# A change to a kernel

A Trainium2 kernel in Tile. Each change is traced through the code before it is run; then its result is given, and at the end why.

## The inputs

From the reference program:

~~~python
D_MODEL = 1024
BATCH = 1
SEQ = 1024
DEPTH = 1
GRID_W = 64
N_HEADS = 8
HEAD_DIM = 64
ATTN_W = N_HEADS * HEAD_DIM
NA_WIN_H = 8
NA_WIN_W = 16
SSM_W = 512
SSM_GROUP = 16
SSM_GROUPS = SSM_W // SSM_GROUP
SSM_STATE = 64
N_DIR = 2
DT_MIN = 1e-3
DT_MAX = 1e-1
LAMBDA_RE_MAX = -1e-4
N_BRANCH = 2
IN_COLS = 3 * ATTN_W + SSM_W + N_BRANCH * D_MODEL
D_FF = 2816
PLE_DIM = 256
RMS_EPS = 1e-6
kernel_name = "hybrid_natten_s5_macaron_block"
~~~

The reference program's inputs, by name, type and shape:

~~~text
x: float32 [1, 1024, 1024]
p: float32 [1, 1, 1024, 256]
ffn1_norm: float32 [1, 1024]
ffn1_w_gate: float32 [1, 1024, 2816]
ffn1_w_up: float32 [1, 1024, 2816]
ffn1_w_down: float32 [1, 2816, 1024]
mix_norm: float32 [1, 1024]
w_in: float32 [1, 1024, 4096]
na_rpb: float32 [1, 8, 15, 31]
ssm_lam_re: float32 [1, 2, 32, 64]
ssm_lam_im: float32 [1, 2, 32, 64]
ssm_log_dt: float32 [1, 2, 32]
ssm_b_re: float32 [1, 2, 32, 64, 16]
ssm_b_im: float32 [1, 2, 32, 64, 16]
ssm_c_re: float32 [1, 2, 32, 16, 64]
ssm_c_im: float32 [1, 2, 32, 16, 64]
ssm_d: float32 [1, 512]
ssm_glu_w: float32 [1, 512, 512]
ssm_glu_b: float32 [1, 512]
w_attn_out: float32 [1, 512, 1024]
w_ssm_out: float32 [1, 512, 1024]
w_out: float32 [1, 1024, 1024]
ffn2_norm: float32 [1, 1024]
ffn2_w_gate: float32 [1, 1024, 2816]
ffn2_w_up: float32 [1, 1024, 2816]
ffn2_w_down: float32 [1, 2816, 1024]
ple_norm: float32 [1, 1024]
ple_w_gate: float32 [1, 1024, 1024]
ple_w_proj: float32 [1, 256, 1024]
final_norm: float32 [1024]
~~~

## The kernel

This version passes the check below. Parts that the changes do not touch are left out, as marked.

~~~python
import math
from contextlib import ExitStack, nullcontext
import concourse.bass as bass
import concourse.tile as tile
from concourse import mybir
from concourse._compat import with_exitstack
F32 = mybir.dt.float32
F32R = mybir.dt.float32r
I32 = mybir.dt.int32
AF = mybir.ActivationFunctionType
ALU = mybir.AluOpType
PSUM = bass.MemoryType.PSUM
DRAM = bass.MemoryType.DRAM
P = 128
SEQ = 1024
HT = 512
NF = 22
NK = 8
NH = 8
GRID = 64
L = 8
NCH = SEQ // L
NPAIR = 16
NPD = 32
XP = 2 * (NCH + 1)
XR = NPAIR * XP
KC0 = (0, 8, 24, 40)
KNC = (24, 32, 32, 24)
# ... lines 29 to 34 left out
PRI = 300
@with_exitstack
def encoder_block(ctx, tc, I, out):
    nc = tc.nc
    V, A, G, T = nc.vector, nc.scalar, nc.gpsimd, nc.tensor
    sb = ctx.enter_context(tc.tile_pool(name="sb", bufs=1))
    ps = ctx.enter_context(tc.tile_pool(name="ps", bufs=8, space=PSUM))
    dr = ctx.enter_context(tc.tile_pool(name="dr", bufs=1, space=DRAM))
# ... lines 43 to 49 left out
    def tl(tag, bufs, shape, dt=F32, name=None):
        return sb.tile(shape, dt, tag=tag, bufs=bufs, name=name or tag)
    NX = 56
    def tx(name, dt=F32R):
        return tl("x", NX, [P, HT], dt, name)
    cur = {"hid": (sb, "x", NX)}
    def at(kind, shape, dt, name):
        pool, tag, bufs = cur[kind]
        return pool.tile(list(shape), dt, tag=tag, bufs=bufs, name=name)
    def tst(name="st"):
        return at("st", [P, 1024], F32, name)
    def tw(name, shape=(P, 1024), dt=F32R):
        return at("w", shape, dt, name)
    def thid(name, shape=(P, HT), dt=F32R):
        return at("hid", shape, dt, name)
    def tmp(name, shape=(P, HT), dt=F32):
        return at("tmp", shape, dt, name)
    def tmq(name, shape=(P, HT)):
        return at("tmp", shape, F32, name)
    def bank(name):
        return ps.tile([P, HT], F32, tag="ps", name=name)
    def dtile(name, shape):
        return dr.tile(list(shape), F32, name=name)
    gains = const("gains", [P, 5, NK])
    nc.scalar.dma_start(gains, I["gains"])
    V.tensor_scalar(gains, gains, -0.5, None, ALU.mult)
    ones = const("ones", [P, P])
    V.memset(ones, 1.0 / SEQ)
    eps = const("eps", [P, 2])
    dummy = eps[:, 1:2]
    eps = eps[:, 0:1]
    V.memset(eps, 1.0e-6)
    A.activation(dummy, eps, AF.Copy)
# ... lines 83 to 99 stand in the diff
    side = {"gen": None, "wait": 0}
    def start(gen):
        side["gen"], side["wait"] = gen, next(gen, None)
        if side["wait"] is None:
            side["gen"] = None
    def tick():
        if side["gen"] is None:
            return
        side["wait"] -= 1
        if side["wait"] <= 0:
            gen, side["gen"] = side["gen"], None
            w = next(gen, None)
            if w is not None:
                side["gen"], side["wait"] = gen, w
    def force():
        side["wait"] = 0
        tick()
    def drain():
        gen, side["gen"] = side["gen"], None
        if gen is not None:
            for _ in gen:
                pass
    def split(hi, lo, src, eng=V):
        A.copy(hi, src)
        return eng.tensor_tensor(lo, src, hi.bitcast(F32), ALU.subtract)
    def ksl(k):
        return slice(k * P, (k + 1) * P)
    def loadw2(src, eng=V):
        st = tst("wst")
        nc.sync.dma_start(st, src)
        hi, lo = tw("wh"), tw("wl")
        split(hi, lo, st, eng)
        return hi, lo
    def loadw(src, eng=V):
        hi, lo = loadw2(src, eng)
        return [(hi[:, ksl(k)], lo[:, ksl(k)]) for k in range(NK)]
    def loadh(src, st_kind="tmp", w_kind="w", eng=V):
        res = []
        for i in range(2):
            st = at(st_kind, [P, HT], F32, "wsh")
            nc.sync.dma_start(st, src[:, i * HT:(i + 1) * HT])
            hi, lo = at(w_kind, [P, HT], F32R, "whh"), at(w_kind, [P, HT], F32R, "whl")
            split(hi, lo, st, eng)
            res += [(hi[:, ksl(k)], lo[:, ksl(k)]) for k in range(4)]
        return res
    def mm3(o, w, x, first, last, more=False):
        (wh, wl), (xh, xl) = w, x
        T.matmul(o, lhsT=wh, rhs=xh, start=first, stop=False, skip_group_check=more)
        T.matmul(o, lhsT=wh, rhs=xl, start=False, stop=False, skip_group_check=more)
        T.matmul(o, lhsT=wl, rhs=xh, start=False, stop=last, skip_group_check=more)
    def hsl(t):
        return slice(t * HT, (t + 1) * HT)
    whole = {}
    def new_h():
        hb = whole["hb"] = tl("h", 1, [P, 2 * XR], F32, "hbuf")
        whole["h"] = hb[:, 0:2 * NK * HT].rearrange("p (j t c) -> p j t c", t=2, c=HT)
        return [[hb[:, (2 * j + t) * HT:(2 * j + t + 1) * HT] for t in range(2)] for j in range(NK)]
# ... lines 157 to 160 left out
        A.activation(r, m, AF.Abs_reciprocal_sqrt, bias=eps)
# ... lines 162 to 164 left out
    class Norm:
        def __init__(self, h, t, acc=None, rs=None):
            self.h, self.t, self.acc, self.rest, self.n = h, t, None, None, HT
# ... lines 168 to 176 left out
        def square(self, j, eng):
# ... lines 178 to 182 left out
            self.more.append(sq)
        def bring(self, j, last):
            if self.acc is None:
                self.acc = bank("ms")[:, 0:self.n]
            sq = tmq("sq", [P, self.n])
            A.activation(sq, self.h[j][self.t], AF.Square)
            T.matmul(self.acc, lhsT=ones, rhs=sq, start=self.rest is None, stop=last)
            self.rest = sq
        def stat(self, r=None, summed=False):
            if summed:
                m = self.acc
            else:
                m = bank("ms")[:, 0:self.n]
                sums = [self.acc] + self.more
                for i, sq in enumerate(sums):
                    T.matmul(m, lhsT=ones, rhs=sq, start=i == 0, stop=i == len(sums) - 1)
# ... lines 199 to 202 left out
        def apply(self, gi, res, every):
            for j in range(NK):
# ... lines 205 to 207 left out
                hi, lo = tx("xh"), tx("xl")
                split(hi, lo, xn)
                res.append((hi, lo))
                yield every
    def halves(h, gi, store=None):
# ... lines 213 to 223 left out
        def second(wait, every):
# ... lines 225 to 228 left out
        return xn, done, first, second
# ... lines 230 to 237 left out
    A7 = ("a12", "a11", "s1", "s2", "s4", "s3", "a22")
    ACC7 = "ZXYXYXX"
    NEW7 = (True, True, True, False, False, False, False)
    class Seven:
        def __init__(self, h, gi, up=None):
            self.h, self.gi, self.plain = h, gi, up is not None
            self.ops = {name: [] for name in ("a21",) + A7}
            self.last = []
            if self.plain:
                self.sq = [thid("sq", dt=F32) for _ in range(NK)]
                self.blk = [[None] * 4 for _ in range(2)]
                for n in (1, 3, 0, 2):
                    for g in range(2):
                        self.blk[g][n] = at("hid", [P, HT], F32, "wblk")
                self.acc, self.rs, self.q = ([up.tile([P, HT], F32, name=n + str(t)) for t in range(2)] for n in ("acc", "rs", "q"))
                self.xg = [[tw("xg", [P, HT], F32) for _ in range(NK)], [tmp("xg") for _ in range(NK)]]
                return
            self.blk = [[at("hid", [P, HT], F32, "wblk") for _ in range(4)] for _ in range(2)]
            self.lo = [tx("wl") for _ in range(4)]
            self.nn = [Norm(h, t, thid("acc", dt=F32), thid("rs", dt=F32)) for t in range(2)]
            self.a21 = [(tx("xh"), tx("xl")) for _ in range(4)]
# ... lines 259 to 264 left out
        def stat(self, t):
            m = bank("ms")
            T.matmul(m, lhsT=ones, rhs=self.acc[t], start=True, stop=True)
# ... lines 268 to 270 left out
        def early(self):
            yield 10
            self.stat(0)
            for j in range(NK):
                self.gain(j, 1)
            yield 2
            for j in range(NK):
                self.scale(j, 0)
            yield 6
            for j in range(NK):
                self.add(j, 1)
            yield 2
            for k in range(4):
                self.put("a12", self.h[4 + k][0])
# ... lines 285 to 287 left out
            for k in range(4):
                self.put("a11", self.h[k][0])
# ... lines 290 to 298 left out
        def put(self, name, src):
            hi, lo = self.a21[len(self.ops[name])] if name == "a21" else (tx("xh"), tx("xl"))
            if self.plain:
                split(hi, lo, src)
                self.ops[name].append((hi, lo))
# ... lines 304 to 316 left out
        def second(self, wait, every):
# ... lines 318 to 326 left out
        A.activation(blk[i], blk[i], AF.Copy, scale=-1.0)
        G.dma_start(blk[i], src, accum_op=ALU.add)
    def b_operand(blk, i, src=None):
        b11, b12, b21, b22 = blk
        if src is None and i in (2, 3, 6):
# ... lines 332 to 334 left out
        hi, lo = tw("wh", [P, HT]), tw("wl", [P, HT])
        mark["ins"] = split(hi, lo, (b21, b11, b11, b11, b22, b12, b11)[i]).ins
        if src is not None and i in (1, 2, 3):
# ... lines 338 to 343 left out
    class Ffn:
# ... lines 345 to 354 left out
        def load_first(self, n, c0=0, c1=HT):
# ... lines 356 to 370 left out
        def sums(self, every):
# ... lines 372 to 383 left out
            def s1(k):
                ss.append(tmp("s12"))
                V.tensor_tensor(ss[k], h[k][1], h[k + 4][1], ALU.add)
            def s3(k):
                V.tensor_tensor(h[k][1], h[k][0], h[k][1], ALU.subtract)
            def s2(k):
# ... lines 390 to 470 left out
        def load(self, item):
            if item[0] == "C":
                return
            if item[0] == "A":
                _, p, i, g = item
# ... lines 476 to 478 left out
            _, i, j = item
# ... lines 480 to 488 left out
        def prep(self, item):
            if item[0] == "C":
                _, c, g = item
# ... lines 492 to 499 left out
            if item[0] == "A":
                _, p, i, g = item
# ... lines 502 to 505 left out
            _, i, j = item
# ... lines 507 to 524 left out
        def run_plain(self, c):
            xg = self.seven.xg[int(c[0]) - 1]
            os_ = [bank(n + c) for n in "gu"]
# ... lines 528 to 540 left out
        def run_a(self, item):
            _, p, i, g = item
# ... lines 543 to 566 left out
        def run(self):
            items = [("C", c, g) for c in C4 for g in range(2)]
# ... lines 569 to 571 left out
            for n, item in enumerate(items):
# ... lines 573 to 596 left out
                _, i, j = item
# ... lines 598 to 636 left out
    def gen_params():
# ... lines 638 to 641 left out
        lr, li, ld = prm[:, 0], prm[:, 1], prm[:, 2]
# ... lines 643 to 669 left out
        s2, c2 = c32("s2"), c32("c2")
        yield 8
        A.activation(s2, y, AF.Sin, scale=0.5)
        A.activation(c2, y, AF.Sin, scale=0.5, bias=hpi)
# ... lines 674 to 676 left out
        V.scalar_tensor_tensor(sn, s2, 2.0, c2, ALU.mult, ALU.mult)
        V.tensor_scalar(cs, cm1, 1.0, None, ALU.add)
        pw = pools["g"].tile([P, (L + 1) * 2 * NPD], F32, tag="em", bufs=1, name="pw").rearrange("p (n r g) -> p n r g", r=2, g=NPD)
# ... lines 680 to 695 left out
        fr, fi = gconst("fr", [P, NPD]), gconst("fi", [P, NPD])
# ... lines 697 to 702 left out
        V.tensor_tensor(fi, fi, t1, ALU.subtract)
        V.tensor_tensor(fi, fi, den, ALU.mult)
        yield 2
        tq = tmp("tq", [P, 4, NPD])
        n = 1
        while n < L:
            a0, a1 = pw[:, 1:n + 1, 0], pw[:, 1:n + 1, 1]
            b0 = pw[:, n:n + 1, 0].broadcast_to([P, n, NPD])
            b1 = pw[:, n:n + 1, 1].broadcast_to([P, n, NPD])
            d0, d1 = pw[:, n + 1:2 * n + 1, 0], pw[:, n + 1:2 * n + 1, 1]
            tt = tq[:, 0:n]
            V.tensor_tensor(d0, a0, b0, ALU.mult)
            V.tensor_tensor(tt, a1, b1, ALU.mult)
            V.tensor_tensor(d0, d0, tt, ALU.subtract)
            V.tensor_tensor(d1, a0, b1, ALU.mult)
            V.tensor_tensor(tt, a1, b0, ALU.mult)
            V.tensor_tensor(d1, d1, tt, ALU.add)
            n *= 2
            yield 2
        pg = gconst("pg", [P, 2, NPD, L])
        pe = gconst("pe", [P, 2, NPD, L + 1])
        w0 = pw[:, 0:1, 0, 0:1]
        for ri in range(2):
            for d in range(2):
                for tab, m, up_ in ((pe, L + 1, d == 0), (pg, L, d == 1)):
                    src = bass.AP(tensor=w0.tensor, offset=w0.offset + ri * NPD + d + (0 if up_ else (m - 1) * 2 * NPD),
                                  ap=[list(w0.ap[0]), [2, NPAIR], [2 * NPD if up_ else -2 * NPD, m]])
                    G.tensor_copy(tab[:, ri, d::2], src)
        rho = const("rho", [P, 2, 2, NPD])
        for r in range(2):
            V.tensor_copy(rho[:, 0, r], pw[:, L, 0])
        V.tensor_copy(rho[:, 1, 0], pw[:, L, 1])
        V.tensor_scalar(rho[:, 1, 1], pw[:, L, 1], -1.0, None, ALU.mult)
        gen.update(fr=fr, fi=fi, pg=pg, pe=pe, rho=rho)
        dk = gconst("dk", [32, NPAIR])
# ... lines 738 to 740 left out
        gen.update(dk=dk, dm=dm)
    bcs = {}
    def load_bc(pr):
        if pr < NPAIR:
            bcs[pr] = pools["g"].tile([P, 6, 2, 16], F32, tag="bc", bufs=1, name="bc")
            nc.sync.dma_start(bcs[pr], I["ssm_bc"][pr])
    def gen_pair(pr):
        pd = slice(2 * pr, 2 * pr + 2)
        bc = bcs.pop(pr)
        bb = pools["g"].tile([P, 3, 2, 16], F32, tag="bb", bufs=1, name="bb")
        t16 = pools["g"].tile([P, 2, 2, 16], F32, tag="t16", bufs=1, name="t16")
# ... lines 752 to 758 left out
        gm = pools["g"].tile([P, 2, 2, L, 16], F32, tag="gm", bufs=1, name="gm")
        em = pools["g"].tile([P, 2, 2, L + 1, 16], F32, tag="em", bufs=1, name="em")
        tv = tmp("tv", [P, 2, 2, L, 16])
        tg = pools["g"].tile([P, 2, 2, L + 1, 16], F32, tag="tg", bufs=1, name="tg")
        def cmul(o, t, k, n, m, c0):
# ... lines 764 to 767 left out
            first, second = c0
            G.tensor_tensor(o, pb(0), ib(first), ALU.mult)
            G.tensor_tensor(t, pb(1), ib(second), ALU.mult)
            G.tensor_tensor(o, o, t, ALU.add)
        cmul(gm, tv, "pg", L, bb, (1, 0))
        cmul(em, tg, "pe", L + 1, bc, (0, 1))
        load_bc(pr + 1)
        for g in range(2):
            ev = em[g * 64:(g + 1) * 64].rearrange("p r d n o -> p r (d n o)")[:, :, 16:16 + 2 * P]
            nc.sync.dma_start(e_d[2 * pr + g].rearrange("(r p) c -> p r c", r=2)[:, :, P:3 * P], ev)
        bd = pools["g"].tile([P, 2, 2, 32], F32, tag="bd", bufs=1, name="bd")
# ... lines 779 to 781 left out
        return lambda: gen_pair_products(pr, gm, em, bd)
    def gen_pair_products(pr, gm, em, bd):
        tp = bank("tp")
        for d in range(2):
            for ri in range(2):
                T.transpose(tp[:, (2 * d + ri) * P:(2 * d + ri + 1) * P],
                            gm[:, ri, d].rearrange("p s i -> p (s i)"), ident)
        fm = tmp("fm")
        for d in range(2):
            A.copy(fm[:, d * 256:(d + 1) * 256].rearrange("p (g r q) -> p g r q", g=2, r=2),
                   tp[:, d * 256:(d + 1) * 256].rearrange("p (r g q) -> p g r q", g=2, r=2))
        nc.scalar.dma_start(f_d[pr], fm)
        kp = bank("kp")
        for d, (o, lag) in enumerate(((128, 0), (0, 1))):
            for ri in range(2):
                T.matmul(kp[0:32, o:o + P], lhsT=bd[:, ri, d],
                         rhs=em[:, ri, d, lag:lag + L].rearrange("p n o -> p (n o)"),
                         start=(ri == 0), stop=(ri == 1))
        ka = pools["g"].tile([32, 240], F32, tag="ka", bufs=1, name="ka")
        A.copy(ka[:, 0:128], kp[0:32, 0:128])
        A.copy(ka[:, 128:240], kp[0:32, 144:256])
        V.tensor_tensor(ka[:, 112:128], ka[:, 112:128], kp[0:32, 128:144], ALU.add)
        V.scalar_tensor_tensor(ka[:, 112:128], gen["dm"], gen["dk"][:, pr:pr + 1], ka[:, 112:128], ALU.mult, ALU.add)
        for g in range(2):
            k0 = ka[g * 16:(g + 1) * 16, (L - 1) * 16:(L - 1) * 16 + 1]
            lags = bass.AP(tensor=k0.tensor, offset=k0.offset, ap=[list(k0.ap[0]), [-16, L], [1, P]])
            nc.sync.dma_start(e_d[2 * pr + g].rearrange("(s i) c -> i s c", s=L)[:, :, 0:P], lags)
    f_cm = tc.tile_pool(name="f1", bufs=1)
    fp = f_cm.__enter__()
    cur.update(tmp=(fp, "m", 18), w=(fp, "w", 12))
    up_cm = tc.tile_pool(name="up", bufs=1)
# ... lines 813 to 816 left out
    def load_x(j, t):
        nc.sync.dma_start(h[j][t], I["xT"][ksl(j), hsl(t)])
    s7 = Seven(h, 0, up)
    def gen_all():
        while "g" not in pools:
# ... lines 822 to 825 left out
        for pr in range(NPAIR):
            fin = gen_pair(pr)
            yield 25 if pr < NPAIR - 2 else 40
            fin()
            yield 4
    def store_h(m, t):
        nc.scalar.dma_start(h_d[:, (2 * m + t) * HT:(2 * m + t + 1) * HT], h[m][t])
    U = {name: [] for name in ("a21",) + A7}
# ... lines 834 to 837 left out
    def u_put(name, src):
        hi, lo = tx("xh"), tx("xl")
        split(hi, lo, src)
        U[name].append((hi, lo))
    def u_norm(j, t):
        with behind_():
            V.scalar_tensor_tensor(h[j][t], h[j][t], gains[:, 1, j:j + 1], un[t].r, ALU.mult, ALU.mult)
        u_put(("a11", "a12", "a21", "a22")[2 * t + j // 4], h[j][t])
    def u_first():
# ... lines 847 to 849 left out
        for j in range(NK):
            u_norm(j, 0)
# ... lines 852 to 856 left out
    for j in range(NK):
# ... lines 858 to 864 left out
    for j in range(NK):
        load_x(j, 1)
    for j in range(NK):
        s7.gain(j, 0)
        s7.add(j, 0)
    pools = {}
    def begun():
        order_cm.__exit__(None, None, None)
        up_cm.__exit__(None, None, None)
        pools["gp"] = tc.tile_pool(name="gp", bufs=1)
        pools["g"] = pools["gp"].__enter__()
    ffn.begun = begun
    start(chain(s7.early(), ffn.sums(1), gen_all()))
    ffn.run()
    drain()
# ... lines 880 to 889 stand in the diff
        o = bank(name)
        for k in range(NK):
            mm3(o, w[k], U[("a11", "a12", "a21", "a22")[2 * t + k // 4]][k % 4], k == 0, k == NK - 1)
# ... lines 893 to 921 stand in the diff
    def new_x():
        xt = tl("h", 1, [P, 2 * XR], F32, "X")
        x0 = xt[:, 0:1]
        X.update(t=x0.tensor, o=x0.offset, p=x0.ap[0], v=xt.rearrange("p (r g n) -> p r g n", r=2, g=NPAIR))
        for r in range(2):
            V.memset(X["v"][:, r, :, 0:1], 0.0)
# ... lines 928 to 934 stand in the diff
        for d in range(2):
            nc.sync.dma_start(fm[d], f_d[pr, :, d * 256:(d + 1) * 256])
        return load_u(pr), fm
    def inject(pr, ut, fm):
        o = bank("inj")
        for g in range(2):
            for d in range(2):
                T.matmul(o[:, (2 * g + d) * NCH:(2 * g + d + 1) * NCH], lhsT=fm[d][:, g * P:(g + 1) * P],
                         rhs=ut[:, g], start=True, stop=True)
        for g in range(2):
            for r in range(2):
                dst = X["v"][g * 64:(g + 1) * 64, r, pr, 1:1 + 2 * NCH]
                src = o[r * 64:(r + 1) * 64, g * 256:(g + 1) * 256]
                if g == r:
                    A.copy(dst, src)
                else:
                    V.tensor_copy(dst, src)
    rho4 = gen["rho"].rearrange("p k r (g d) -> p k (r g) d", d=2)
    sc = const("sc", [P, 2, 2 * NPAIR, 2])
    s0 = sc[:, 0:1, 0:1, 0:1]
    cross = bass.AP(tensor=s0.tensor, offset=s0.offset + 6 * NPAIR,
                    ap=[list(s0.ap[0]), [-2 * NPAIR, 2], [1, 2 * NPAIR]])
    cross1 = sc[:, 0].rearrange("p (r g) d -> p r (g d)", r=2)
    scan = {"c": 0}
    def scan_steps(n):
        for c in range(scan["c"], min(scan["c"] + n, NCH)):
            x0, x1 = (xap(o, [[XP, 2 * NPAIR], [257 - 2 * o, 2]]) for o in (c, c + 1))
            both = xap(c, [[0, 2], [XP, 2 * NPAIR], [257 - 2 * c, 2]])
# ... lines 963 to 966 left out
    def ssm_load(pr):
        ms = []
        for g in range(2):
            em = ta("emi")
            nc.sync.dma_start(em, e_d[2 * pr + g])
            ms.append(em.rearrange("p (a b) -> p a b", a=3))
        return ms, load_u(pr)
    def ssm_out(pr, ms, ut):
        xs = tmp("xs", [P, 2, 2, NCH])
        for g in range(2):
            for r in range(2):
                s0 = X["v"][g * 64:(g + 1) * 64, r, pr, 0:1]
                both = bass.AP(tensor=s0.tensor, offset=s0.offset, ap=[list(s0.ap[0]), [NCH + 2, 2], [1, NCH]])
                (A.copy if g == r else V.tensor_copy)(xs[r * 64:(r + 1) * 64, g], both)
        def go():
            o = bank("yo")
            for g in range(2):
                oo = o[:, g * NCH:(g + 1) * NCH]
                T.matmul(oo, lhsT=ms[g][:, 0], rhs=ut[:, g], start=True, stop=False)
                for d in range(2):
# ... lines 987 to 1018 stand in the diff
            n = 12 * TN[v]
# ... lines 1020 to 1034 stand in the diff
        V.tensor_tensor_reduce(out=sm.rearrange("p (r c) -> p r c", c=n), in0=s3,
                               in1=tab.rearrange("p (r c) -> p r c", c=n), scale=-1.0, scalar=3.0e38,
                               op0=ALU.add, op1=ALU.min, accum_out=st[:, 0:1])
        A.activation(sm, sm, AF.Exp, bias=st[:, 0:1], scale=-1.0, accum_out=st[:, 1:2])
        V.reciprocal(st[:, 2:3], st[:, 1:2])
        A.activation(sm, sm, AF.Copy, scale=st[:, 2:3])
        return sm
    def attn_turn(cb, sm):
        kp = 4 * KNC[cb]
        tp = bank("pt")
        for g in range(3):
            T.transpose(tp[0:kp, ksl(g)], sm[:, g * kp:(g + 1) * kp], ident)
        ph, pl = ta("pth", dt=F32R), ta("ptl", dt=F32R)
        A.copy(ph[0:kp], tp[0:kp, 0:384])
        V.tensor_tensor(pl[0:kp], tp[0:kp, 0:384], ph[0:kp].bitcast(F32), ALU.subtract)
        return ph, pl
    def attn_values(hd, rb, cb, O, ph, pl):
        kp = 4 * KNC[cb]
        hl = vld[hd, cb]
        for g in range(3):
            T.matmul(O[:, ksl(cb)], lhsT=hl[0:kp, rb + g], rhs=ph[0:kp, ksl(g)], start=(g == 0), stop=False,
                     skip_group_check=True)
            T.matmul(O[0:64, ksl(cb)], lhsT=hl[0:kp, rb + g, 0:64], rhs=pl[0:kp, ksl(g)], start=False, stop=(g == 2),
                     skip_group_check=True)
        if cb == 3:
            ot, ol = tmp("ot"), tmp("ol")
            A.copy(ol[0:64], O[64:128])
            V.tensor_tensor(ot[0:64].rearrange("p (r b c) -> p b r c", r=8, b=4),
# ... lines 1063 to 1081 stand in the diff
        return w
    def glu_half(t):
        os_ = [bank("glu") for _ in range(4)]
        for k in range(4):
            w = glu_w(k)
            y = tmp("yh", dt=F32R), tmp("yl", dt=F32R)
            split(*y, ygs[t, k])
            yield 2
            for m in range(4):
                mm3(os_[m], (w[:, 0, ksl(m)], w[:, 1, ksl(m)]), y, k == 0, k == 3)
        for m in range(4):
            sg = tmp("sg")
            A.activation(sg, os_[m], AF.Sigmoid, bias=glub[:, m:m + 1])
            V.tensor_tensor(sg, sg, ygs.pop((t, m)), ALU.mult)
            nc.scalar.dma_start(y2_d[ksl(m), hsl(t)], sg)
        yield 2
    stored, ready = set(), set()
# ... lines 1099 to 1118 stand in the diff
        while 0 not in ready:
            scan_steps(1)
            yield 1
        units = [(hd, rb, cb) for hd in range(NH) for rb in range(2) for cb in range(4)]
        n = len(units)
        load_tab(0, 0)
        load_k(0)
        load_q(0, 0)
        for cb in range(4):
            load_v(0, cb)
        for _ in range(6):
# ... lines 1130 to 1132 left out
        lo, so = {}, {}
        for j in range(n + 5):
            if j < n:
                hd, rb, cb = units[j]
                b = 2 * hd + rb
                load_tab(b + cb // 2, (1, 2, 0, 0)[cb]) if cb < 3 else None
                if cb == 1 and rb == 0:
                    load_q(hd, 1)
                if cb == 1 and rb == 1 and hd + 1 < NH:
                    while hd + 1 not in ready:
                        yield 1
# ... lines 1144 to 1150 stand in the diff
                pts[j - 2] = attn_turn(units[j - 2][2], sms.pop(j - 2))
            if 0 <= j - 4 < n:
                hd, rb, cb = units[j - 4]
                if cb == 0:
                    O[hd, rb] = bank("O")
                attn_values(hd, rb, cb, O[hd, rb], *pts.pop(j - 4))
# ... lines 1157 to 1174 stand in the diff
        glu_load(0)
        yield 5
        glu_act(0)
        glu_load(1)
        yield 2
        glu_act(1)
        for t in range(2):
            yield from glu_half(t)
    start(mixer_side())
# ... lines 1184 to 1194 stand in the diff
        split(hi, lo, st)
# ... lines 1196 to 1231 stand in the diff
            for k in range(0, 4, 2):
                st = tst("br")
                nc.sync.dma_start(st.rearrange("p (k c) -> p k c", k=2),
                                  o_d[k * P:(k + 2) * P, hsl(t)].rearrange("(k p) c -> p k c", p=P))
                for i in range(2):
                    hi, lo = tx("bh"), tx("bl")
                    split(hi, lo, st[:, hsl(i)])
                    res.append((hi, lo))
            return res
        for k in range(4):
            st = tmp("br")
            hi, lo = tx("bh"), tx("bl")
            nc.sync.dma_start(st.rearrange("p (s c) -> p s c", s=L),
                              y2_d[ksl(k)].rearrange("p (s c) -> p s c", s=L)[:, :, t * 64:(t + 1) * 64])
            sv = st.rearrange("p (s c) -> p c s", s=L)
            hv, lv = (x.rearrange("p (c s) -> p c s", s=L) for x in (hi, lo))
            split(hv, lv, sv)
            res.append((hi, lo))
        return res
    def load_was(m):
        st = tst("wst")
        nc.sync.dma_start(st, I["was"][m])
        res = []
        for i in range(2):
            hi, lo = tx("wh"), tx("wl")
            split(hi, lo, st[:, hsl(i)])
            res += [(hi[:, ksl(k)], lo[:, ksl(k)]) for k in range(4)]
# ... lines 1259 to 1264 stand in the diff
            b = (2, 0, 1, 3)[i]
            kind, m = pairs[n]
            w = ((m, 4 + m) if kind == "qk" else (16 + 2 * m, 17 + 2 * m))[b % 2]
            blk = sblk.setdefault(n, [None] * 4)
            blk[b] = tmp("blk")
            nc.sync.dma_start(blk[b], win[w][:, hsl(b // 2)])
    def s_prep(n, i):
        smade[n, i] = b_operand(sblk[n], i)
    def s_out(n, c, t, second, src):
        kind, m = pairs[n]
        if kind == "g":
            if c == "21":
# ... lines 1277 to 1283 stand in the diff
            A.activation(hi, src, AF.Copy, scale=0.125)
            V.scalar_tensor_tensor(lo, src, 0.125, hi.bitcast(F32), ALU.mult, ALU.subtract)
        else:
            def view(x):
                return x.rearrange("p (b r c) -> p r b c", b=4, r=8)
            sv = src.rearrange("p (r b c) -> p r b c", r=8, b=4)
# ... lines 1290 to 1296 stand in the diff
        if i in (0, 2, 3):
            c, a = (("11", "Z"), None, ("22", "Y"), ("12", "X"))[i]
            z[c] = tmp("z" + c)
            A.copy(z[c], o[a])
            return
        c, a = {1: ("11", "X"), 4: ("12", "Y"), 5: ("22", "X"), 6: ("21", "X")}[i]
# ... lines 1303 to 1308 stand in the diff
        if NEW7[i]:
# ... lines 1310 to 1321 stand in the diff
            s_load(*items[done_["l"]])
            done_["l"] += 1
# ... lines 1324 to 1335 stand in the diff
        nc.sync.dma_start(s3, s_d[k])
        s3s.append(s3)
    oy, W0 = [[], []], []
    for n, item in enumerate(items):
        s_ahead(n + 1)
        if n in (1, 2):
            for k in range(2):
                u_put("s3", s3s.pop(0))
        if n == len(items) - 6:
            drain()
            oy[0].append(load_br(0, 0))
        if n == len(items) - 5:
            W0.append(load_was(0))
            W0.append(load_was(1))
        if n == len(items) - 4:
            oy[0].append(load_br(0, 1))
        if n == len(items) - 3:
            oy[1].append(load_br(1, 0))
# ... lines 1354 to 1359 stand in the diff
    h = new_h()
    for t in range(2):
        for j in range(NK):
            nc.sync.dma_start(h[j][t], h_d[:, (2 * j + t) * HT:(2 * j + t + 1) * HT])
    def h2_block(j, t):
        return h2_d[:, (2 * j + t) * HT:(2 * j + t + 1) * HT]
    def merged(m, t):
        s7.nn[t].add(m)
        nc.scalar.dma_start(h2_block(m, t), h[m][t])
    def load_h2(j, t):
        nc.sync.dma_start(h[j][t], h2_block(j, t))
# ... lines 1371 to 1373 left out
    def branches(W, todo):
        for i, t, b in todo:
            o = banks[i, t, b] = bank("br")
            for k in range(4):
                mm3(o, W[i][4 * b + k], oy[t][b][k], k == 0, k == 3)
                tick()
    def gates(m, t):
        gts = []
        for b in range(2):
            gt = tmp("gt")
            nc.sync.dma_start(gt, g_d[8 * b + m, :, hsl(t)])
            A.activation(gt, gt, AF.Sigmoid)
            gts.append(gt)
        return gts
    def gated(gts, m, i, t):
        mg[m, t] = thid("mg", dt=F32)
        with tc.high_priority(offset=PRI):
            for b, gt in enumerate(gts):
                V.tensor_tensor(gt, banks.pop((i, t, b)), gt, ALU.mult)
            V.tensor_tensor(mg[m, t], gts[0], gts[1], ALU.add)
    def out_place(n, j):
        return I["wout"][j + (n // 2) * 4][:, (n % 2) * HT:(n % 2 + 1) * HT]
    def out_load(n):
        for j in range(4):
            blk[j][n] = at("hid", [P, HT], F32, "wblk")
            nc.sync.dma_start(blk[j][n], out_place(n, j))
    def out_left(i, j):
        a, b, c, d = (mg.get((m, t)) for t in range(2) for m in (j, 4 + j))
        def s1():
            ss[j] = thid("ss", dt=F32)
            V.tensor_tensor(ss[j], c, d, ALU.add)
        def s2():
            V.tensor_tensor(ss[j], ss[j], a, ALU.subtract)
            V.tensor_tensor(c, a, c, ALU.subtract)
        def s4():
            V.tensor_tensor(b, b, ss[j], ALU.subtract)
        return (b, a, ss.get(j), ss.get(j), b, c, d)[i], {1: s1, 2: s2, 3: s4}.get(i)
    def out_prep(i, j):
        src, then = out_left(i, j)
# ... lines 1413 to 1417 left out
    def out_run(i, j):
        a, (hi, lo) = made.pop((i, j))
        for q in range(4):
            if NEW7[i] and j == 0:
                acc[ACC7[i], q] = bank("d" + ACC7[i].lower())
            mm3(acc[ACC7[i], q], (hi[:, ksl(q)], lo[:, ksl(q)]), a, NEW7[i] and j == 0, j == 3, not NEW7[i])
            tick()
            if j == 3:
                m, t = q + (4 if i in (2, 3, 4, 5) else 0), 1 if i in (2, 5, 6) else 0
                with tc.high_priority(offset=PRI):
# ... lines 1428 to 1431 left out
    blk = [[None] * 4 for _ in range(4)]
    steps = [(i, j) for i in range(7) for j in range(4)]
    LA = 6
    for m0 in range(0, NK, 2):
# ... lines 1436 to 1439 left out
        for t in range(2):
            for i in range(2):
                if t == 1 and 0 < m0 < NK - 2:
                    Wn.append(loadh(I["was"][m0 + 2 + i]))
# ... lines 1444 to 1446 left out
            if m0 == NK - 2 and t == 0:
                for s_ in steps[:LA]:
                    out_prep(*s_)
# ... lines 1450 to 1453 left out
    for n_, (i, j) in enumerate(steps):
# ... lines 1455 to 1472 left out
    def ple_ahead():
        ple_w(0)
        for k in range(2):
            st = tmp("pst")
            nc.sync.dma_start(st, I["pT"][ksl(k), hsl(0)])
            phl[k, 0] = (tx("pph"), tx("ppl"))
            split(*phl[k, 0], st)
        wpp.append(loadh(I["wpp"][0], w_kind="hid"))
        ple_w(1)
    ffn.hooks["B", 6, 2] = ple_ahead
    start(chain(s7.second(10, 1), ffn.sums(2)))
# ... lines 1484 to 1486 left out
    QT = HT // 2
    parts = [(0, 0, HT), (1, 0, QT), (1, QT, HT)]
    class Fin(Norm):
        def __init__(self, part):
            t, c0, c1 = parts[part]
            self.h = [[hj[t][:, c0:c1]] for hj in h]
            self.t, self.acc, self.rest, self.n = 0, None, None, c1 - c0
            self.a0, self.rs, self.more = None, None, []
            self.osl = slice(t * HT + c0, t * HT + c1)
    fin = [Fin(i) for i in range(3)]
    def products(m, part):
        t, c0, c1 = parts[part] if part < 3 else (1, 0, HT)
        n = c1 - c0
        a, b = bank("pg")[:, 0:n], bank("pp")[:, 0:n]
        for k in range(NK):
            mm3(a, W[m][k], [x[:, c0:c1] for x in pn[t][k]], k == 0, k == NK - 1)
            tick()
        for k in range(2):
            mm3(b, wpp[m // 4][(m % 4) * 2 + k], [x[:, c0:c1] for x in phl[k, t]], k == 0, k == 1)
            tick()
        return a, b, tmp("ps", [P, n]), h[m][t][:, c0:c1]
# ... lines 1508 to 1511 left out
        A.activation(hm, hm, AF.Copy, scale=gains[:, 4, m:m + 1])
    def embed(m, part):
        a, b, s, hm = products(m, part)
        with tc.high_priority(offset=PRI):
# ... lines 1516 to 1520 left out
    def finish(part, js=range(0, NK, 2)):
        f = fin[part]
        t, c0, c1 = parts[part]
        hv = whole["h"][:, :, t, c0:c1]
# ... lines 1525 to 1549 left out
    steps = [(m, 0) for m in range(4)] + [(m, 3) for m in range(4)] + [(m, 0) for m in range(4, NK)]
    steps += [(4, 3), (5, 3), (6, 1), (7, 1)]
    ahead = {0: (2,), 1: (3,), 3: (4,), 5: (5,), 6: (6,), 7: (7,)}
    for n, (m, part) in enumerate(steps):
        ple_w(*ahead.get(n, ()))
        if n == 0:
            for k in range(2):
                st = tmp("pst")
                nc.sync.dma_start(st, I["pT"][ksl(k), hsl(1)])
                phl[k, 1] = (tx("pph"), tx("ppl"))
                split(*phl[k, 1], st)
            wpp.append(loadh(I["wpp"][1], w_kind="hid"))
# ... lines 1562 to 1569 left out
def _layout(x, p, ffn1_norm, ffn1_w_gate, ffn1_w_up, ffn1_w_down, mix_norm, w_in, na_rpb,
# ... lines 1571 to 1610 left out
    src = np.concatenate([rpb, np.full((NH, 1), NEG, np.float32)], 1)
    tabs = []
    for rb in range(2):
# ... lines 1614 to 1616 left out
        for cb in (0, 1, 3):
            c, kc = 16 * cb + cc, KC0[cb] + np.arange(KNC[cb])
            c0 = np.clip(c - 8, 0, 48)[:, None]
# ... lines 1620 to 1641 left out
~~~

## The check

Each version is built for the chip and then run in the instruction-level simulator with its race detector on. The run must end, and the outputs must be finite and agree with the reference within bounds. A version can fail by a data race, a semaphore race, a deadlock, NaN or inf, wrong values, a read of memory that it has not written, or a refusal by the build. The simulator fills memory that was never written with NaN and refuses most reads of bytes that still belong to an earlier tile. Tile gives a tile its slot at its first write; tiles of one tag take their slots in the order in which the code first writes them, while other ready work may be reordered; a deadlock over slots is found when the kernel is built.

## Change 1, to the kernel above

~~~diff
--- before.py
+++ after.py
@@ -83,17 +83,17 @@
     ident = const("ident", [P, P])
     glub = const("glub", [P, 4], 64)
     h_d = dtile("h_d", [P, NK * SEQ])
-    u_d = dtile("u_d", [NPD, P, NCH])
+    u_d = dtile("u_d", [4, P, L, NCH])
     a1_d = dtile("a1_d", [NF // 2, 7, P, HT])
     a2_d = dtile("a2_d", [NF // 2, 7, P, HT])
     h2_d = dtile("h2_d", [P, NK * SEQ])
-    v_d = dtile("v_d", [SEQ, 1024])
+    v_d = dtile("v_d", [NH, 4 * GRID, 512])
     q_d = dtile("q_d", [4, 2, P, SEQ])
     k_d = dtile("k_d", [4, 2, P, SEQ])
     s_d = dtile("s_d", [4, P, HT])
     o_d = dtile("o_d", [512, SEQ])
     g_d = dtile("g_d", [16, P, SEQ])
-    y_d = dtile("y_d", [NPD, P, NCH])
+    y_d = dtile("y_d", [4, P, L, NCH])
     y2_d = dtile("y2_d", [512, SEQ])
     f_d = dtile("f_d", [NPAIR, P, 512])
     e_d = dtile("e_d", [NPD, P, 384])
@@ -880,10 +880,10 @@
     pools["gp"].__exit__(None, None, None)
     f_cm.__exit__(None, None, None)
     win = I["win"]
-    NM = 22
+    NM = 24
     ap_cm = tc.tile_pool(name="ap", bufs=1, reuse_waits="tile")
     ap_ = ap_cm.__enter__()
-    cur.update(st=(ap_, "k4", 3), w=(ap_, "m", NM), tmp=(ap_, "m", NM))
+    cur.update(st=(ap_, "k4", 2), w=(ap_, "m", NM), tmp=(ap_, "m", NM))
     def ta(name, shape=(P, 384), dt=F32):
         return ap_.tile(list(shape), dt, tag="a", bufs=12, name=name)
     def proj(w, t, name):
@@ -893,29 +893,28 @@
             tick()
         return o
     def u_second():
-        yield 10
+        yield 6
         un[1].stat()
         yield 1
+        for j in (0, 1, 2, 3, 4, 5, 6, 7):
+            u_norm(j, 1)
+            yield 1
+        yield 3
         for k in range(4):
-            u_norm(k, 1)
-            yield 1
-            u_norm(4 + k, 1)
             G.tensor_tensor(h[4 + k][1], h[k][1], h[4 + k][1], ALU.add)
             s3 = tmp("s3")
             G.tensor_tensor(s3, h[k][0], h[k][1], ALU.subtract)
-            nc.scalar.dma_start(s_d[k], s3)
-            yield 1
+            nc.gpsimd.dma_start(s_d[k], s3)
+            yield 3
+            u_put("s1", h[4 + k][1])
         for k in range(4):
-            u_put("s1", h[4 + k][1])
             G.tensor_tensor(h[4 + k][1], h[4 + k][1], h[k][0], ALU.subtract)
-            yield 1
+            yield 2
+            u_put("s2", h[4 + k][1])
         for k in range(4):
-            u_put("s2", h[4 + k][1])
             G.tensor_tensor(h[4 + k][0], h[4 + k][0], h[4 + k][1], ALU.subtract)
-            yield 1
-        for k in range(4):
+            yield 2
             u_put("s4", h[4 + k][0])
-            yield 1
     X = {}
     def xap(off, dims):
         return bass.AP(tensor=X["t"], offset=X["o"] + off, ap=[list(X["p"])] + [list(d) for d in dims])
@@ -928,7 +927,9 @@
             V.memset(X["v"][:, r, :, XP - 1:XP], 0.0)
     def load_u(pr):
         ut = ta("ut", [P, 2, NCH])
-        nc.sync.dma_start(ut, u_d[2 * pr:2 * pr + 2].rearrange("g p c -> p g c"))
+        for g in range(2):
+            i0 = (2 * pr + g) % 8 * 16
+            nc.sync.dma_start(ut[:, g], u_d[pr // 4, i0:i0 + 16].rearrange("i s c -> s i c"))
         return ut
     def inject_load(pr):
         fm = [ta("fmi", [P, 256]) for _ in range(2)]
@@ -987,32 +988,29 @@
                     T.matmul(oo, lhsT=ms[g][:, 1 + d], rhs=xs[:, g, d], start=False, stop=(d == 1))
             ys = tmp("ys", [P, 2, NCH])
             A.copy(ys, o[:, 0:2 * NCH].rearrange("p (g c) -> p g c", g=2))
-            nc.scalar.dma_start(y_d[2 * pr:2 * pr + 2].rearrange("g p c -> p g c"), ys)
+            for g in range(2):
+                o0 = (2 * pr + g) % 8 * 16
+                nc.scalar.dma_start(y_d[pr // 4, o0:o0 + 16].rearrange("o t c -> t o c"), ys[:, g])
         return go
-    vdr = v_d.rearrange("(r c) d -> r c d", c=GRID)
-    khs, qs, vld, tabs = {}, {}, {}, {}
-    kl_ = {}
+    vdr = v_d.rearrange("h (r c) d -> h r c d", r=4)
+    vds = v_d.rearrange("h p (g a d) -> p g a h d", g=4, a=2)
+    khl, qs, vld, tabs = {}, {}, {}, {}
+    halves2 = slice(0, 64), slice(64, P)
     def load_k(hd):
         hp, i = hd // 2, hd % 2
-        ds = slice(i * 64, (i + 1) * 64)
-        if not kl_:
-            kl_["t"] = ap_.tile([P, SEQ], F32R, tag="k4", bufs=3, name="kl")
-        kh = khs[hd] = ap_.tile([P, SEQ], F32R, tag="k4", bufs=3, name="kh")
-        for s_ in (slice(0, 64), slice(64, P)):
-            nc.sync.dma_start(kh[s_].bitcast(F32), k_d[hp, 0, ds])
-        nc.sync.dma_start(kl_["t"][ds].bitcast(F32), k_d[hp, 1, ds])
+        t = khl[hd] = ap_.tile([P, SEQ], F32R, tag="k4", bufs=2, name="khl")
+        for a, s_ in enumerate(halves2):
+            nc.sync.dma_start(t[s_].bitcast(F32), k_d[hp, a, halves2[i]])
     def load_q(hd, rb):
         hp, i = hd // 2, hd % 2
-        ds, other = slice(i * 64, (i + 1) * 64), slice((1 - i) * 64, (2 - i) * 64)
-        q = qs[hd, rb] = tmp("qs", dt=F32R)
-        nc.sync.dma_start(q[ds].bitcast(F32), q_d[hp, 0, ds, hsl(rb)])
-        nc.sync.dma_start(q[other].bitcast(F32), q_d[hp, 1, ds, hsl(rb)])
+        qs[hd, rb] = [tmp("q" + n, dt=F32R) for n in "hl"]
+        for a in range(2):
+            for s_ in halves2:
+                nc.sync.dma_start(qs[hd, rb][a][s_].bitcast(F32), q_d[hp, a, halves2[i], hsl(rb)])
     def load_v(hd, cb):
         n = 4 * KNC[cb]
         hl = tmp("vhl", [P, 4, 2 * 64], F32R)
-        for g in range(4):
-            nc.sync.dma_start(hl[0:n, g].bitcast(F32),
-                              vdr[4 * g:4 * g + 4, KC0[cb]:KC0[cb] + KNC[cb], hd * 128:(hd + 1) * 128])
+        nc.sync.dma_start(hl[0:n].rearrange("p g d -> p (g d)").bitcast(F32), vdr[hd, :, KC0[cb]:KC0[cb] + KNC[cb]])
         vld[hd, cb] = hl
     def load_tab(b, v):
         if b < 2 * NH:
@@ -1020,15 +1018,12 @@
             tabs[b, v] = ta("tb")[:, 0:n]
             nc.sync.dma_start(tabs[b, v], I["tabs"][b, :, TOFF[v]:TOFF[v] + n])
     def attn_scores(hd, rb, cb):
-        ds = slice((hd % 2) * 64, (hd % 2 + 1) * 64)
         n = KNC[cb]
         nk = 12 * n
-        q = qs[hd, rb][:, ksl(cb)]
-        def kv(kt):
-            return kt.rearrange("p (r c) -> p r c", c=GRID)[:, 4 * rb:4 * rb + 12, KC0[cb]:KC0[cb] + n]
+        kv = khl[hd].rearrange("p (r c) -> p r c", c=GRID)[:, 4 * rb:4 * rb + 12, KC0[cb]:KC0[cb] + n]
         s3 = bank("s")[:, 0:nk].rearrange("p (r c) -> p r c", c=n)
-        T.matmul(s3, lhsT=q, rhs=kv(khs[hd]), start=True, stop=False)
-        T.matmul(s3, lhsT=q[ds], rhs=kv(kl_["t"])[ds], start=False, stop=True)
+        for a in range(2):
+            T.matmul(s3, lhsT=qs[hd, rb][a][:, ksl(cb)], rhs=kv, start=a == 0, stop=a == 1)
         sm = ta("sm")[:, 0:nk]
         tab = tabs[2 * hd + rb, KVAR[cb]]
         st = ap_.tile([P, 4], F32, tag="stat", bufs=4, name="stat")
@@ -1063,19 +1058,16 @@
                             O[0:64].rearrange("p (b r c) -> p b r c", b=4, r=8),
                             ol[0:64].rearrange("p (b r c) -> p b r c", b=4, r=8), ALU.add)
             nc.scalar.dma_start(o_d[hd * 64:(hd + 1) * 64, hsl(rb)], ot[0:64])
-    ydr = y_d.rearrange("g (t o) c -> g o t c", o=16)
     ygs = {}
     def glu_load(t):
         for m in range(4):
             yt = ygs[t, m] = tmp("yt")
-            yv = yt.rearrange("p (t c) -> p t c", t=4)
-            for g in range(8):
-                nc.sync.dma_start(yv[g * 16:(g + 1) * 16], ydr[8 * m + g][:, 4 * t:4 * t + 4])
+            nc.sync.dma_start(yt, y_d[m, :, 4 * t:4 * t + 4].rearrange("p t c -> p (t c)"))
     def glu_act(t):
         for m in range(4):
             A.activation(ygs[t, m], ygs[t, m], AF.Gelu_apprx_tanh)
     def glu_w(k):
-        w = ap_.tile([P, 2, HT], F32R, tag="k4", bufs=3, name="wgl")
+        w = ap_.tile([P, 2, HT], F32R, tag="k4", bufs=2, name="wgl")
         raw = tmp("wgs")
         nc.sync.dma_start(raw, I["wglu"][k])
         split(w[:, 0], w[:, 1], raw)
@@ -1099,20 +1091,16 @@
     SO = 56
     def mixer_side():
         yield from u_second()
-        while 1 not in stored:
+        while 3 not in stored:
             yield 1
-        yield 4
+        yield 8
         new_x()
         ld = {}
+        for pr in range(2):
+            ld[pr] = inject_load(pr)
+        yield 6
         for pr in range(NPAIR):
-            if pr in (0, 8):
-                while 2 * (pr // 8) + 1 not in stored:
-                    yield 1
-                yield 4
-                ld[pr] = inject_load(pr)
-                ld[pr + 1] = inject_load(pr + 1)
-                yield 6
-            if pr % 8 < 6:
+            if pr + 2 < NPAIR:
                 ld[pr + 2] = inject_load(pr + 2)
             inject(pr, *ld.pop(pr))
             yield 3
@@ -1144,7 +1132,7 @@
                     load_q(hd + 1, 0)
                 if rb == 0 and cb == 2 and hd + 1 in ready:
                     load_k(hd + 1)
-                if rb == 1 and cb == 2 and hd + 1 < NH and hd + 1 not in khs:
+                if rb == 1 and cb == 2 and hd + 1 < NH and hd + 1 not in khl:
                     load_k(hd + 1)
                 sms[j] = attn_scores(hd, rb, cb)
             if 0 <= j - 2 < n:
@@ -1157,18 +1145,16 @@
                 if rb == 1 and hd + 1 < NH:
                     load_v(hd + 1, cb)
             scan_steps(2)
-            yield 4
+            if j >= n:
+                lo[j - n] = ssm_load(j - n) if j - n < 3 else None
+            yield 4 if j % 4 == 3 else 3
         scan_steps(NCH)
-        DL = 3
-        for p in range(NPAIR + DL):
-            if p == 0:
-                for q in range(2):
-                    lo[q] = ssm_load(q)
-            if p + 2 < NPAIR:
+        for p in range(NPAIR + 1):
+            if 3 <= p + 2 < NPAIR:
                 lo[p + 2] = ssm_load(p + 2)
             if p < NPAIR:
                 so[p] = ssm_out(p, *lo.pop(p))
-            if 0 <= p - 1 < NPAIR:
+            if p > 0:
                 so.pop(p - 1)()
             yield 2
         yield 3
@@ -1184,11 +1170,14 @@
     W = [loadh(win[12 + m], "hid", "hid") for m in range(2)]
     W += [loadh(win[14 + m], "tmp", "w") for m in range(2)]
     Wv = []
-    def load_wv(k):
+    def load_wv():
+        k = len(Wv)
+        if k == NK:
+            return
         st = tmp("wvs")
         nc.sync.dma_start(st, I["wv"][k // 2][:, hsl(k % 2)])
-        if k < 3:
-            w = ap_.tile([P, 2, HT], F32R, tag="k4", bufs=3, name="wv4")
+        if k < 2:
+            w = ap_.tile([P, 2, HT], F32R, tag="k4", bufs=2, name="wv4")
             hi, lo = w[:, 0], w[:, 1]
         else:
             hi, lo = tw("wvh", [P, HT]), tw("wvl", [P, HT])
@@ -1196,36 +1185,39 @@
         Wv.append((hi, lo))
     for t in range(2):
         for m in range(4):
-            if t == 0 or m > 1:
-                load_wv(len(Wv))
+            if t == 1:
+                load_wv()
             o = proj(W[m], t, "sin")
             su = tmp("su")
             with tc.high_priority(offset=PRI):
                 A.copy(su.rearrange("p (s c) -> p c s", s=L), o.rearrange("p (c s) -> p c s", s=L))
-            for g in range(8):
-                nc.sync.dma_start(u_d[8 * m + g].rearrange("(s i) c -> i s c", s=L)[:, :, t * 64:(t + 1) * 64],
-                                  su[g * 16:(g + 1) * 16].rearrange("i (s c) -> i s c", s=L))
+            nc.sync.dma_start(u_d[m, :, :, t * 64:(t + 1) * 64],
+                              su.rearrange("i (s c) -> i s c", s=L))
             if t == 1:
                 stored.add(m)
-    while len(Wv) < NK:
-        load_wv(len(Wv))
-    def value(tt):
-        o = bank("v")
-        t, c0 = tt // 4, (tt % 4) * P
+    def values(t):
+        os_ = [bank("v") for _ in range(4)]
         for k in range(NK):
+            load_wv()
+            if t == 1 and k == 2:
+                s_ahead(-2)
+            if t == 1 and k == 5:
+                s_ahead(0)
             wh, wl = Wv[k]
-            xh, xl = (x[:, c0:c0 + P] for x in U[("a11", "a12", "a21", "a22")[2 * t + k // 4]][k % 4])
-            T.matmul(o, lhsT=xh, rhs=wh, start=(k == 0), stop=False)
-            T.matmul(o, lhsT=xh, rhs=wl, start=False, stop=False)
-            T.matmul(o, lhsT=xl, rhs=wh, start=False, stop=(k == NK - 1))
-            tick()
-        vh, vl = tmp("vh", dt=F32R), tmp("vl", dt=F32R)
-        with tc.high_priority(offset=PRI):
-            A.copy(vh, o)
-            V.tensor_tensor(vl, o, vh.bitcast(F32), ALU.subtract)
-        dst = v_d[tt * P:(tt + 1) * P, :].rearrange("p (h a d) -> p h a d", h=NH, a=2)
-        for i, x in enumerate((vh, vl)):
-            nc.scalar.dma_start(dst[:, :, i], x.rearrange("p (h d) -> p h d", h=NH).bitcast(F32))
+            xs = U[("a11", "a12", "a21", "a22")[2 * t + k // 4]][k % 4]
+            for i in range(4):
+                xh, xl = (x[:, ksl(i)] for x in xs)
+                T.matmul(os_[i], lhsT=xh, rhs=wh, start=(k == 0), stop=False)
+                T.matmul(os_[i], lhsT=xh, rhs=wl, start=False, stop=False)
+                T.matmul(os_[i], lhsT=xl, rhs=wh, start=False, stop=(k == NK - 1))
+                tick()
+        for i in range(4):
+            vh, vl = tmp("vh", dt=F32R), tmp("vl", dt=F32R)
+            with tc.high_priority(offset=PRI):
+                A.copy(vh, os_[i])
+                V.tensor_tensor(vl, os_[i], vh.bitcast(F32), ALU.subtract)
+            for j, x in enumerate((vh, vl)):
+                nc.scalar.dma_start(vds[ksl(i % 2), 2 * t + i // 2, j], x.rearrange("p (h d) -> p h d", h=NH).bitcast(F32))
     def load_br(t, b):
         res = []
         if b == 0:
@@ -1259,6 +1251,9 @@
         return res
     pairs = [("qk", 0), ("qk", 1), ("g", 0), ("qk", 2), ("g", 1), ("qk", 3)] + [("g", m) for m in range(2, 8)]
     items = [(n, i) for n in range(len(pairs)) for i in range(7)]
+    for n in range(7, len(items), 7):
+        items[n - 1:n + 1] = items[n], items[n - 1]
+    later = []
     sblk, smade, sacc, sz = {}, {}, {}, {}
     def s_load(n, i):
         if i < 4:
@@ -1277,7 +1272,7 @@
                 z, src = tmp("z21"), src
                 A.copy(z, src)
                 src = z
-            (nc.scalar if c == "21" else nc.sync).dma_start(g_d[2 * m + second, :, hsl(t)], src)
+            later.append((nc.sync, g_d[2 * m + second, :, hsl(t)], src))
             return
         hi, lo = tmp("qkh", dt=F32R), tmp("qkl", dt=F32R)
         if second:
@@ -1290,7 +1285,7 @@
             A.copy(view(hi), sv)
             V.tensor_tensor(view(lo), sv, view(hi).bitcast(F32), ALU.subtract)
         for i, x in enumerate((hi, lo)):
-            nc.scalar.dma_start((k_d if second else q_d)[m, i, :, hsl(t)], x.bitcast(F32))
+            later.append((nc.scalar, (k_d if second else q_d)[m, i, :, hsl(t)], x.bitcast(F32)))
     def s_evac(n, i):
         o = sacc
         z = sz.setdefault(n, {})
@@ -1303,6 +1298,10 @@
         if c != "21":
             V.tensor_tensor(z[c], o[a], z[c], ALU.add)
         s_out(n, c, int(c[0]) - 1, int(c[1]) - 1, o[a] if c == "21" else z.pop(c))
+    def s_store():
+        while later:
+            q, dst, src = later.pop(0)
+            q.dma_start(dst, src)
     def s_run(n, i):
         hi, lo = smade.pop((n, i))
         a = ACC7[i]
@@ -1310,12 +1309,15 @@
             sacc[a] = bank("p" + a.lower())
         for k in range(4):
             mm3(sacc[a], (hi[:, ksl(k)], lo[:, ksl(k)]), U[A7[i]][k], NEW7[i] and k == 0, k == 3, not NEW7[i])
+            if k == 2:
+                s_store()
+                if i == 1 and n > 0 and pairs[n - 1][0] == "qk":
+                    m = pairs[n - 1][1]
+                    ready.update((2 * m, 2 * m + 1))
             tick()
         with tc.high_priority(offset=PRI):
             s_evac(n, i)
-        if i == 6 and pairs[n][0] == "qk":
-            ready.update((2 * pairs[n][1], 2 * pairs[n][1] + 1))
-    LL, LP = 5, 2
+    LL, LP = 4, 2
     done_ = {"l": 0, "p": 0}
     def s_ahead(n):
         while done_["l"] < min(len(items), n + LL):
@@ -1324,12 +1326,8 @@
         while done_["p"] < min(len(items), n + LP):
             s_prep(*items[done_["p"]])
             done_["p"] += 1
-    for tt in range(NK):
-        if tt == 4:
-            s_ahead(-2)
-        if tt == 6:
-            s_ahead(0)
-        value(tt)
+    for t in range(2):
+        values(t)
     s3s = []
     for k in range(4):
         s3 = tmp("s3")
@@ -1354,6 +1352,7 @@
         if n == len(items) - 2:
             oy[1].append(load_br(1, 1))
         s_run(*item)
+    s_store()
     ap_cm.__exit__(None, None, None)
     lp = ctx.enter_context(tc.tile_pool(name="lt", bufs=1, reuse_waits="tile"))
     cur.update(tmp=(lp, "m", 17), w=(lp, "w", 20))
~~~

### Trace

1. The hunks in order.
   - DRAM: `u_d`, `y_d` become `[4, P, L, NCH]`; `v_d` becomes `[NH, 256, 512]`.
   - Pool `ap`: tag `m` goes 22→24, tag `k4` goes 3→2.
   - `u_second`: new order and yields; the `s_d` store moves to the gpsimd queue.
   - `load_u` and the `y_d` store: one DMA per group.
   - Attention: `khl` holds hi over lo, `qs` is two tiles, `load_v` is one DMA, scores are two full matmuls.
   - `glu_load`, `glu_w`: new view, `k4` with 2 slots.
   - `mixer_side`: waits for `3 in stored`; three `ssm_load`s move into the attention tail; the `go` loop changes.
   - `load_wv`, `values`: four PSUM banks at once.
   - `items`: swap at pair boundaries; `later`/`s_store` defer stores; `ready` moves; `LL` 5→4.

2. Space: `m` tiles are 128×512 fp32, 2048 B per partition, so two more add 4096 B. A `k4` tile is 1024 fp32, 4096 B, and one is dropped. The net change is 0.

3. `u_d`. The writer puts `su` as `[128, 8, 64]` into `u_d[m, :, :, t*64:(t+1)*64]`. Pair 0 reads m=0, rows 0-15 and 16-31; pair 5 reads m=1, rows 32-47 and 48-63; pair 15 reads m=3, rows 96-111 and 112-127. Viewed `s i c`, partition is s*16+i, the former layout. Does a `[8,16,128]` source into a `[128,128]` slice build? The removed `load_v` moved a `[4, KNC, 128]` source into `hl[0:n, g]`, the same form, so this dimension split is accepted. Both groups of `ut` are written before `inject`.

4. `y_d`. `ys[:, g]` has partition t*16+o and goes to `"o t c -> t o c"` of 16 channels. `glu_load` reads `[128, 4, 128]` at `4*t`, contiguous 512 per channel, giving (t c) per row as `yv` did. All eight groups of each m are written over 16 pairs, before `glu_load` in code. These are DRAM tiles, whose dependencies Tile tracks.

5. `v_d`. Token block tt=4t+i holds grid rows 2tt, 2tt+1, so g=tt//2=2t+i//2 and row offset (i%2)*128; this is `vds[ksl(i % 2), 2 * t + i // 2, j]`. For t=1, i=3: g=3, rows 128-255. The read `vdr[hd, :, KC0:...]` gives partition r*KNC+c and 512 columns (g a d), which is `hl`'s `[4, 128]` row. With KNC=32, n=128, in bounds.

6. Scores. `khl` has hi in partitions 0-63 and lo in 64-127; each `q` tile carries the same half twice. The two matmuls give qh·(kh+kl) plus ql·(kh+kl), a superset of the old three products. Both operands cover all 128 partitions and both are written on both halves. The first matmul has `start`, the second `stop`, in one bank, as the Trainium skill's PSUM page asks for a group.

7. `k4` with two slots. `Wv[0]`, `Wv[1]` occupy it until `values(1)`. `khl[0]` is first written after `ready` holds 0, later in code. `khl[hd+1]` comes at unit 8hd+2 or 8hd+6, `khl[hd+2]` at the earliest at 8hd+10, after `khl[hd]`'s last score at 8hd+7. `glu_w` uses each tile in its own trip. `load_br` and `load_was` staging follows `drain()`. No last access depends on a later tile of the tag.

8. `u_second` against its readers. Each `proj` gives 8 ticks. Stat runs at tick 6, `u_norm(j, 1)` at ticks 7 to 14, so a21 and a22 are complete before t=1 begins after tick 32. The `s1` puts land at 21-30, `s2` at 32-38, `s4` at 40-46. Tag `x` then asks for 56 U tiles while `W[1]` still holds two until its k=7 matmuls. Can that lock? Those matmuls read only a22 and `W[1]`, already placed, so they run and free the slots; the cycle does not form. `X` takes the `h` slot only after all of this in code.

9. `Wv`: four loads during t=1, four at k=0..3 of `values(0)`; k=0 finds `len(Wv)` 5, so every `Wv[k]` exists. Tag `m` then holds 12 for `Wv`, 4 blocks and 4 weight tiles at k=5 of `values(1)`: 20. PSUM has 4 `v` banks plus a transient `inj`, under 8.

10. Item swap. Positions 5..8 read (0,5),(1,0),(0,6),(1,1). (1,0) opens bank Z; (0,6) continues X; (1,1) opens the new X after (0,6)'s evacuation. `sz` is keyed by n, and `sblk` too. Every prep follows its loads: (1,0) needs block 2, loaded at the same position earlier.

11. Deferred stores. What can `later` lose? Sources are tiles (`z21` is copied out of the bank, hi/lo are `tmp`), and the next `s_run` issues them at k==2; the final `s_store()` stands before `ap_cm.__exit__`. `ready` for pair n-1 is set at (n,1) after `s_store`, which has just stored (n-1,6). So k_d and q_d are written in code before any load.

12. Tag `m` in attention, counted by code order. Side: 4 q, 4 v, 2 `ot`/`ol`: 10. Main: 3 prepared items at 2 tiles is 6, blocks at most 5, z and pending outputs about 2: 13. Sum 23 of 24. The GLU phase: 8 `yt` plus 2 or 3 beside 13, at most 24. Some in-place block lines are left out, yet the deferred DMAs depend on no later tile, so they release regardless.

13. Tag `a`, 12 slots. In the tail at j=n+2 the loads hold 9 and one pth/ptl pair holds 2: 11. Entries 3 and 4 of `lo` become None; is None ever popped? p=1 stores `lo[3]`, p=2 stores `lo[4]`, each before its pop at p=3, 4. At p=1 pairs 0..3 are live, 12 tiles, exactly full; pair 0 is released by `so.pop(0)()`, before `ssm_load(4)`. The last trip p=16 only runs `go` for 15.

14. The gpsimd store of `s3` is a plain DMA, legal on that queue; the later `s_d` read is tracked.

15. The riskiest new access is the deferred q/k store against `load_q`/`load_k`; it is closed by `ready.update` standing after `s_store()` in (n,1). The next is the full `a` tag, closed by the count of 12. No fault was found, so the forecast is a pass, with residual doubt over slot pressure near left-out lines.

Verdict before the run: it passes the check (chance of passing: 82 in 100).

### Result

The version passed the check.

## Why change 1 passed

A near version produced NaN or inf:

~~~text
NonfiniteError: g_d_85 has 65536 nan elements, 100%
~~~

From that version to this one:

~~~diff
--- before.py
+++ after.py
@@ -1353,4 +1353,5 @@
             oy[1].append(load_br(1, 1))
         s_run(*item)
+    s_store()
     ap_cm.__exit__(None, None, None)
     lp = ctx.enter_context(tc.tile_pool(name="lt", bufs=1, reuse_waits="tile"))
~~~

The change turns the q, k and gate stores into entries of `later`. `s_out` runs inside `s_evac`, after the `for k in range(4)` loop of `s_run`, while `s_store()` fires at `k == 2`. Each entry therefore waits for the next `s_run`, and the last item has none.

The swap loop over `range(7, len(items), 7)` stops at 77, so the last item is still (11, 6): `pairs[11]` is ("g", 7), with c = "21", t = 1 and second = 0. Its entry is `g_d[14, :, hsl(1)]`, 128 × 512 = 65536 elements. The `s_store()` placed after the items loop and before `ap_cm.__exit__` issues it, while the `z21` tile still belongs to the open pool.

The near version lacks only that line. Its message gives "65536 nan elements, 100%", exactly one such block. The check fills unwritten memory with NaN, and the block's reader is `gates`, which loads `g_d[8 * b + m, :, hsl(t)]`, here b = 1, m = 6, t = 1. The message does not name the block or the reader, so that pair is likely rather than shown. The rule comes from the code and the check's text: a deferred queue needs a flush after its last producer.

On a chip. No chip run of this version is shown, and a pass in the simulator leaves that open.

The trace in hindsight. The forecast was right. Step 11 decided it: it asked "What can `later` lose?" and closed with the final `s_store()` before `ap_cm.__exit__`, the line the near version lacks. Step 15 ranked the `ready` order and the `a` tag above that flush. Recounted: the ticks of step 8 (puts at 21 to 30, 32 to 38, 40 to 46), the 20 tiles of step 9 as a ceiling (at k=5 of `values(1)` the code has already made the last reads of `Wv[2]` to `Wv[4]`, so by code order those kinds hold 14), the swap of step 10, and the 11 and 12 `a` tiles of step 13 all hold. Step 12 rests on an estimate ("about 2") and on left-out block lines; the pass settles that the build found no slot deadlock there, and that the split DMA views of steps 3 to 5 build and give right values.

To carry over. When stores are deferred into a list that the next loop trip issues, check that what the last trip appends is also issued, before its source pool closes and before the DRAM block is read.
